# A change to a kernel

A Trainium2 kernel in Tile for eight cores. Each change is traced through the code before it is run; then its result is given, and at the end why.

## The inputs

From the reference program:

~~~python
D_MODEL = 1024
BATCH = 1
SEQ = 256
DEPTH = 1
DEC_BATCH = 1
DEC_SEQ = 512
PAST_LEN = 128
GRID_W = 64
N_MEM = 256
ATT_HEADS = 8
ATT_KV_HEADS = 2
HEAD_DIM = 64
ATT_WIDTH = ATT_HEADS * HEAD_DIM
KV_WIDTH = ATT_KV_HEADS * HEAD_DIM
Q_BLOCK = 128
ROPE_THETA = 10000.0
ROPE_AXIS_DIM = HEAD_DIM // 2
CONV_WIDTH = D_MODEL - ATT_WIDTH
CONV_KSIZE = 31
MIX_WIDTH = ATT_WIDTH + CONV_WIDTH
IN_WIDTH = ATT_WIDTH + 2 * KV_WIDTH + 2 * CONV_WIDTH
MEM_HEADS = 4
MEM_HEAD_DIM = D_MODEL // MEM_HEADS
N_GROUPS = 4
EXPERTS_PER_GROUP = 8
N_EXPERTS = N_GROUPS * EXPERTS_PER_GROUP
TOP_K = 2
D_EXPERT = 256
LN_EPS = 1e-5
RMS_EPS = 1e-6
DEEPNORM_ALPHA = (2.0 * DEPTH) ** 0.25
DEEPNORM_BETA = (8.0 * DEPTH) ** -0.25
kernel_name = 'hybrid_bidir_encoder_gqa_conformer_hmoe'
~~~

The reference program's inputs, by name, type and shape, before any split over the cores:

~~~text
x_prompt: bfloat16 [1, 256, 1024]
x_sample: bfloat16 [1, 512, 1024]
mem_prompt: bfloat16 [1, 256, 1024]
mem_sample: bfloat16 [1, 256, 1024]
ln_in_g: bfloat16 [1024]
ln_in_b: bfloat16 [1024]
ln_mem_g: bfloat16 [1024]
ln_mem_b: bfloat16 [1024]
w_in: bfloat16 [1, 1024, 1792]
q_norm_g: bfloat16 [1, 64]
k_norm_g: bfloat16 [1, 64]
conv_w: bfloat16 [1, 31, 512]
conv_b: bfloat16 [1, 512]
conv_ln_g: bfloat16 [1, 512]
conv_ln_b: bfloat16 [1, 512]
w_mix_out: bfloat16 [1, 1024, 1024]
ln1_g: bfloat16 [1, 1024]
ln1_b: bfloat16 [1, 1024]
w_cq: bfloat16 [1, 1024, 1024]
w_ck: bfloat16 [1, 1024, 1024]
w_cv: bfloat16 [1, 1024, 1024]
w_co: bfloat16 [1, 1024, 1024]
ln2_g: bfloat16 [1, 1024]
ln2_b: bfloat16 [1, 1024]
w_router_g: bfloat16 [1, 1024, 4]
b_router_g: bfloat16 [1, 4]
w_router_e: bfloat16 [1, 4, 1024, 8]
b_router_e: bfloat16 [1, 4, 8]
w_e_gate: bfloat16 [1, 32, 1024, 256]
w_e_up: bfloat16 [1, 32, 1024, 256]
w_e_down: bfloat16 [1, 32, 256, 1024]
ln3_g: bfloat16 [1, 1024]
ln3_b: bfloat16 [1, 1024]
~~~

## The kernel

This version passes the check below. Parts that the changes do not touch are left out, as marked.

~~~python
from concourse.libnrt import PhysicalAddress, get_dma_mask_from_physical, logical_to_physical_core_id
import ml_dtypes
import numpy as np
from concourse import mybir
import concourse.bass as bass
BF = mybir.dt.bfloat16
F = mybir.dt.float32
I32 = mybir.dt.int32
A = mybir.AluOpType
AF = mybir.ActivationFunctionType
X = mybir.AxisListType.X
G8 = [list(range(8))]
ALPHA = 2.0 ** 0.25
NS = 48
MW = 448
W = 158
MESH = ("core_a", "core_b", "hbm")
def input_shard_spec():
    return {
        "w_ck": (None, None, MESH),
        "w_cv": (None, None, MESH),
        "mem_prompt": (None, MESH, None),
        "mem_sample": (None, MESH, None),
    }
def _tables():
    tab = np.zeros((8, 128, 132), np.float32)
    inv = 10000.0 ** (-np.arange(0, 32, 2, dtype=np.float32) / 32)
    for c in range(8):
# ... lines 29 to 31 left out
        ang = np.concatenate([(pos // 64)[:, None] * inv, (pos % 64)[:, None] * inv], -1).astype(np.float32)
        tab[c, :, 0:64] = np.repeat(np.cos(ang), 2, axis=1)
        s = np.repeat(np.sin(ang), 2, axis=1)
        s[:, 0::2] *= -1
        tab[c, :, 64:128] = s
        tab[c, :, 128] = float(c != 0)
        tab[c, :, 129] = float(c != 7)
        tab[c, 0:32, 130] = 1.0
        tab[c, 64:128, 130] = 1.0
    cst = np.zeros((128, 480), np.float32)
    cst[:, 0:128] = np.eye(128)
    cst[:, 128:256] = np.triu(np.ones((128, 128)), 1)
    cst[:, 256:352] = np.arange(96)[None]
    cst[:, 352:480] = 1.0
    return tab, cst.astype(ml_dtypes.bfloat16)
def kernel(tc, ins, outs):
    nc = tc.nc
    V, S, Gp, T = nc.vector, nc.scalar, nc.gpsimd, nc.tensor
    pid = nc.partition_id()
    tab_np, cst_np = _tables()
    tab_d = nc.inline_tensor(tab_np, name="tab")
    cst_d = nc.inline_tensor(cst_np, name="cst")
    xp, xs = ins["x_prompt"][0], ins["x_sample"][0]
    def act(out, in_, func=AF.Identity, **kw):
        return S.activation(out, in_, func, **kw)
    def a2a(dst, src, how, pat):
        with tc.collective(replica_groups=G8, shared_outs=[dst], sems=1) as cc:
            (recv,) = cc.sems
            cc.remote_dma_broadcast_einops(dst, src, remote_sem=recv, **{how: pat})
            cc.wait_inc(recv, 16, acquire=[dst])
    import contextlib
    with contextlib.ExitStack() as es:
# ... lines 64 to 69 left out
        def bank(dt=F, tag=None):
            tag = tag or ("s" if dt is F else "t")
            return pps[tag].tile([128, 512 if dt is F else 1024], dt, tag="b", name="bk")
        def fill(n, src):
            pw = bank(tag="s")
            for _ in range(n):
                T.matmul(pw[:, 0:src.shape[1]], lhsT=wu[:, 0:128], rhs=src, start=True, stop=True)
        tctr = [0]
        def st(shape, dt, name=None):
            tctr[0] += 1
            return cp.tile(shape, dt, name=f"{name or 't'}{tctr[0]}", tag=f"{name or 't'}{tctr[0]}")
        e2_cm = tc.sbuf_pool(name="e2", bufs=1, side="right")
        e2 = e2_cm.__enter__()
        ep_cm = tc.sbuf_pool(name="ep", bufs=1)
        ep = ep_cm.__enter__()
        xa = ep.tile([128, 1024], BF, name="xa")
        xb = ep.tile([96, 1024], BF, name="xb")
        cst = cp.tile([128, 480], BF, name="cst")
        tab = cp.tile([128, 132], F, name="tab")
        vr = cp.tile([72, 128], BF, name="vr")
        cwr = cp.tile([124, 128], BF, name="cwr")
        qg = cp.tile([128, 2, 64], BF, name="qg")
        mh = cp.tile([128, 16], F, name="mh")
        V.memset(xa[32:64, :], 0.0)
        V.memset(xb[64:96, :], 0.0)
        V.memset(mh[:], -0.5)
        row = {}
        r = 0
        vecs = ["ln_in_g", "ln_in_b", "ln_mem_g", "ln_mem_b", "ln1_g", "ln1_b", "ln2_g", "ln2_b",
                "conv_ln_g", "conv_ln_b"]
        for n in vecs:
            row[n] = r
            r += 4 if n.startswith("conv") else 8
        def load_vec(eng, n):
            v = ins[n]
            v = v[0] if len(v.shape) == 2 else v
            k = v.shape[0] // 128
            eng.dma_start(out=vr[row[n]:row[n] + k, :], in_=v.rearrange("(k p) -> k p", p=128))
        wq = ep.tile([128, 8, 768], BF, name="wq")
        wc = ep.tile([128, 8, 1024], BF, name="wc")
        wck = e2.tile([128, 8, 128], BF, name="wck")
        wcv = e2.tile([128, 8, 128], BF, name="wcv")
        wm = wp.tile([128, 8, 1024], BF, name="wm")
        wcq = wp.tile([128, 8, 1024], BF, name="wcq")
        w_in = ins["w_in"][0].rearrange("(k p) n -> p k n", p=128)
        w_mix = ins["w_mix_out"][0]
        Y = nc.sync
        S.dma_start(out=xb[0:32, :], in_=ins["mem_prompt"][0])
        Y.dma_start(out=xa[64:128, :], in_=xs[bass.ds(pid * 64, 64), :])
        S.dma_start(out=xb[32:64, :], in_=ins["mem_sample"][0])
# ... lines 120 to 124 left out
        S.dma_start(out=cst[:], in_=cst_d[:, :])
        load_vec(S, vecs[0])
        load_vec(S, vecs[1])
        S.dma_start(out=cwr[:], in_=ins["conv_w"][0].rearrange("t (c p) -> (t c) p", p=128))
        Y.dma_start(out=tab[:], in_=tab_d[bass.ds(pid, 1)].rearrange("o p c -> (o p) c"))
        cvb = cp.tile([1, 512], BF, name="cvb")
        wr = cp.tile([128, 8, 36], BF, name="wr")
        br = cp.tile([1, 36], BF, name="br")
        g3 = cp.tile([128, 1024], BF, name="g3")
        b3 = cp.tile([128, 1024], BF, name="b3")
# ... lines 135 to 146 left out
        def gate(t, src):
            V.tensor_copy(t, src)
        def gate_p(t, src):
            Gp.tensor_copy(t, src)
        def loads_1():
            for t, n in ((wck, "w_ck"), (wcv, "w_cv")):
                gate(t[:, :, 0:1], kvT[:, 0:8].unsqueeze(2))
                Y.dma_start(out=t[:], in_=ins[n][0].rearrange("(k p) n -> p k n", p=128))
            gate(wm[:, :, 0:1], kvT[:, 0:8].unsqueeze(2))
            for h in range(2):
                Y.dma_start(out=wm[64 * h:64 * h + 64, 0:4, :],
                            in_=w_mix[256 * h:256 * h + 256, :].rearrange("(i d) n -> d i n", d=64))
            for i in range(4, 8, 2):
                Y.dma_start(out=wm[:, i:i + 2, :], in_=w_mix.rearrange("(k p) n -> p k n", p=128)[:, i:i + 2, :])
            gate(wcq[:, :, 0:1], kvT[:, 0:8].unsqueeze(2))
            for i in range(0, 8, 2):
                Y.dma_start(out=wcq[:, i:i + 2, :], in_=ins["w_cq"][0].rearrange("(k p) n -> p k n", p=128)[:, i:i + 2, :])
        def loads_2():
            gate_p(wr[:, :, 0:1], mkv[:, 512:520].unsqueeze(2))
            gate_p(g3[:, 0:1], mkv[:, 512:513])
            gate_p(b3[:, 0:1], mkv[:, 512:513])
            gate_p(br[0:1, 0:36], mkv[0:1, 512:548])
            Y.dma_start(out=wr[:, :, 0:4], in_=ins["w_router_g"][0].rearrange("(k p) g -> p k g", p=128))
            for g in range(4):
                Y.dma_start(out=wr[:, :, 4 + 8 * g:12 + 8 * g], in_=ins["w_router_e"][0, g].rearrange("(k p) e -> p k e", p=128))
            Y.dma_start(out=br[:, 0:4], in_=ins["b_router_g"][0:1, :])
            Y.dma_start(out=br[:, 4:36], in_=ins["b_router_e"].rearrange("o g e -> o (g e)"))
            Y.dma_start(out=g3[:], in_=ins["ln3_g"][:, :].to_broadcast([128, 1024]))
            Y.dma_start(out=b3[:], in_=ins["ln3_b"][:, :].to_broadcast([128, 1024]))
        ident, tri, iota, ones = cst[:, 0:128], cst[:, 128:256], cst[:, 256:352], cst[:, 352:480]
        identf = cp.tile([128, 128], F, name="identf")
        V.tensor_copy(identf[:], ident)
        wu = cp.tile([128, 512], BF, name="wu")
        V.memset(wu[:], 0.0)
        wu2 = cp.tile([128, 512], BF, name="wu2")
        V.memset(wu2[:], 0.0)
        def warm_after(n, src):
            S.copy(wu2[0:src.shape[0], 0:1], src)
            fill(n, wu2[:])
        warm = cp.tile([1, 2], F, name="warm")
        act(warm[:], mh[0:1, 0:2], AF.Tanh)
        vT = cp.tile([128, 32], F, name="vT")
        vT2 = cp.tile([128, 40], F, name="vT2")
        cwT = cp.tile([128, 124], F, name="cwT")
        hcl = cp.tile([128, 8], F, name="hcl")
        dg = e2.tile([128, 124, 128], BF, name="dg")
        def diag_pool(i0, i1):
            Gp.affine_select(out=dg[:, i0:i1, :], in_=cwT[:, i0:i1].unsqueeze(2).broadcast_to([128, i1 - i0, 128]),
                             pattern=[[0, i1 - i0], [-1, 128]], compare_op=A.is_equal, fill=0.0, base=0, channel_multiplier=1)
        def diag_act(i0, i1):
            for i in range(i0, i1):
                S.mul(dg[:, i, :], ident, cwT[:, i:i + 1])
        def late_vecs():
            V.tensor_copy(vT2[:], pv3[:, 32:72])
            V.tensor_scalar(out=hcl[:], in0=vT2[:, 32:40], scalar1=0.5 / ALPHA, scalar2=None, op0=A.mult)
        def vt(n, k):
            c = row[n] + k
            return vT[:, c:c + 1] if c < 32 else vT2[:, c - 32:c - 31]
        def ln_stats(halves, n, eps=1e-5, warm=0):
            p = n
            s6 = st([128, 12], F, "s6")
            for i, hf in enumerate(halves):
                V.bn_stats(out=s6[0:p, 6 * i:6 * i + 6], in_=hf)
                if warm and i == 0:
                    warm_after(warm, s6[0:p, 0:1])
            mv = st([128, 2], F, "mv")
            V.bn_aggr(out=mv[0:p, :], in_=s6[0:p, :])
            ve = st([128, 1], F, "ve")
            V.tensor_scalar(out=ve[0:p, :], in0=mv[0:p, 1:2], scalar1=eps, scalar2=None, op0=A.add)
            rs = st([128, 1], F, "rs")
            Gp.tensor_tensor(out=rs[0:p, :], in0=ve[0:p, :], in1=mh[0:p, 0:1], op=A.pow)
            return mv, rs
        def ln_apply(halves, n, dst, mv, rs):
            p = n
            nm = st([128, 1], F, "nm")
            V.scalar_tensor_tensor(out=nm[0:p, :], in0=mv[0:p, 0:1], scalar=-1.0, in1=rs[0:p, :], op0=A.mult, op1=A.mult)
            act(dst[0:p, 512:1024], halves[1], scale=rs[0:p, :], bias=nm[0:p, :])
            V.tensor_scalar(out=dst[0:p, 0:512], in0=halves[0], scalar1=mv[0:p, 0:1], scalar2=rs[0:p, :],
                            op0=A.subtract, op1=A.mult)
        def ln(halves, n, dst, eps=1e-5, warm=0):
            mv, rs = ln_stats(halves, n, eps, warm)
            if dst is not None:
                ln_apply(halves, n, dst, mv, rs)
            return mv, rs
        def tevac(i, out, in_, gname, bname, k):
            if i % 2:
                act(out, in_, scale=vt(gname, k), bias=vt(bname, k))
            else:
                V.tensor_scalar(out=out, in0=in_, scalar1=vt(gname, k), scalar2=vt(bname, k), op0=A.mult, op1=A.add)
        xha = ep.tile([128, 1024], F, name="xha")
        xhb = ep.tile([96, 1024], F, name="xhb")
        hTh = ep.tile([128, 8, 30], BF, name="hTh")
        hTa = cp.tile([128, 8, 128], BF, name="hTa")
        hT = hTa
        mT = ep.tile([128, 8, 64], BF, name="mT")
        pst = tc.manual_schedule(engines={mybir.EngineType.PE, mybir.EngineType.DVE, mybir.EngineType.Pool, mybir.EngineType.Activation})
        pst.__enter__()
        fill(18, wu[:])
        pv1, pv2 = bank(BF), bank(BF)
        T.transpose(pv1[:, 0:124], cwr[:], ident[0:124, 0:124])
        T.transpose(pv2[:, 0:32], vr[0:32, :], ident[0:32, 0:32])
        fill(10, wu[:])
        xah, xbh = [[t[:, 0:512], t[:, 512:1024]] for t in (xa, xb)]
        mva, rsa = ln_stats(xah, 128)
        ln_apply(xah, 128, xha, mva, rsa)
        mvb, rsb = ln_stats(xbh, 96)
        V.tensor_copy(vT[:], pv2[:, 0:32])
        V.tensor_scalar(out=cwT[:], in0=pv1[:, 0:124], scalar1=0.5, scalar2=None, op0=A.mult)
        diag_pool(0, 10)
        pa = [bank(tag="h"), bank(tag="h")]
        for k in range(8):
            T.transpose(pa[k // 4][:, (k % 4) * 128:(k % 4 + 1) * 128], xha[:, k * 128:(k + 1) * 128], identf[:])
        for k in (0, 4, 1, 5, 2, 6, 3, 7):
            tevac(k // 4, hT[:, k, :], pa[k // 4][:, (k % 4) * 128:(k % 4 + 1) * 128], "ln_in_g", "ln_in_b", k)
        ln_apply(xbh, 96, xhb, mvb, rsb)
        for s0, c2 in ((32, 129), (49, 128)):
            V.tensor_scalar(out=hT[:, :, s0:s0 + 15], in0=hT[:, :, s0:s0 + 15], scalar1=tab[:, c2:c2 + 1], scalar2=None, op0=A.mult)
        diag_act(20, 27)
        tA = cp.tile([128, 2, 64], F, name="tA")
        tB = cp.tile([128, 2, 32, 2], F, name="tB")
        for i in (1, 0):
            Gp.tensor_tensor(out=tA[:, i, :], in0=tab[:, 0:64], in1=qg[:, i, :], op=A.mult)
            for o in range(2):
                Gp.tensor_tensor(out=tB[:, i, :, o], in0=tab[:, 64:128].rearrange("p (i o) -> p i o", o=2)[:, :, o],
                                 in1=qg[:, i, :].rearrange("p (i o) -> p i o", o=2)[:, :, 1 - o], op=A.mult)
        diag_pool(10, 20)
        zq, zk = bank(), bank()
        for k in range(8):
            T.matmul(zk[:, 0:256], lhsT=hT[:, k, :], rhs=wq[:, k, 512:768], start=k == 0, stop=k == 7)
            T.matmul(zq[:], lhsT=hT[:, k, :], rhs=wq[:, k, 0:512], start=k == 0, stop=k == 7)
        pz = [bank(), bank(), bank(tag="h"), bank(tag="h")]
        for c in range(4):
            T.matmul(pz[c][:, 0:2 * W], lhsT=wu[0:1, 0:128], rhs=wu[0:1, 0:2 * W], start=True, stop=False, skip_group_check=True)
        def glu_in(c, k, o, n, src):
            for s in range(2):
                T.matmul(pz[c][:, s * W + o:s * W + o + n], lhsT=wc[:, k, s * 512 + c * 128:s * 512 + (c + 1) * 128], rhs=src,
                         start=False, stop=False, skip_group_check=True)
        def glu_main(k):
            for c in range(4):
                glu_in(c, k, 0, 128, hT[:, k, :])
        def rope(z, nh, ti, out_ap, nm, between=None):
            sq = ep.tile([128, nh, 64], F, name="sq" + nm, tag="rt" + nm)
            act(sq[:], z, AF.Square)
            if nh == 2:
                diag_act(27, 31)
            ss = ep.tile([128, nh], F, name="ss" + nm)
            V.reduce_sum(out=ss[:], in_=sq[:], axis=X)
            V.tensor_scalar(out=ss[:], in0=ss[:], scalar1=1.0 / 64, scalar2=1e-6, op0=A.mult, op1=A.add)
            rs = ep.tile([128, nh], F, name="rs" + nm)
            if between:
                between()
            Gp.tensor_tensor(out=rs[:], in0=ss[:], in1=mh[:, 0:nh], op=A.pow)
            zn = ep.tile([128, nh, 64], F, name="zn" + nm)
            t2 = ep.tile([128, nh, 32, 2], F, name="t2" + nm, tag="rt" + nm)
            for o in range(2):
                V.tensor_tensor(out=t2[:, :, :, o], in0=z.rearrange("p h (i o) -> p h i o", o=2)[:, :, :, 1 - o],
                                in1=tB[:, ti, :, o].unsqueeze(1).broadcast_to([128, nh, 32]), op=A.mult)
            V.tensor_tensor(out=zn[:], in0=z, in1=tA[:, ti, :].unsqueeze(1).broadcast_to([128, nh, 64]), op=A.mult)
            V.tensor_tensor(out=zn[:], in0=zn[:], in1=t2[:].rearrange("p h i o -> p h (i o)"), op=A.add)
            for h0 in range(0, nh, 4):
                n = min(nh, 4)
                dst = out_ap if nh == 2 else out_ap[:, h0 // 4]
                V.tensor_tensor(out=dst, in0=zn[:, h0:h0 + n], in1=rs[:, h0:h0 + n].unsqueeze(2).broadcast_to([128, n, 64]), op=A.mult)
            return sq, rs
        pbh = bank(tag="t")
        for k in range(8):
            T.transpose(pbh[:, k * 32:(k + 1) * 32], xhb[64:96, k * 128:(k + 1) * 128], identf[64:96, 64:96])
        glu_main(0)
        glu_main(1)
        kr = ep.tile([128, 2, 64], BF, name="kr")
        vv = ep.tile([128, 128], BF, name="vv")
        S.copy(vv[:], zk[:, 128:256])
        rope(zk[:, 0:128].rearrange("p (h d) -> p h d", d=64), 2, 1, kr[:], "k")
        hl = ep.tile([128, 8, 30], F, name="hl")
        g0, b0 = row["ln_in_g"], row["ln_in_b"]
        V.tensor_tensor(out=hl[:], in0=pbh[:, 0:256].rearrange("p (k c) -> p k c", c=32)[:, :, 0:30],
                        in1=vT[:, g0:g0 + 8].unsqueeze(2).broadcast_to([128, 8, 30]), op=A.mult)
        V.tensor_tensor(out=hTh[:], in0=hl[:], in1=vT[:, b0:b0 + 8].unsqueeze(2).broadcast_to([128, 8, 30]), op=A.add)
        for o in range(2):
            V.tensor_scalar(out=hTh[:, :, 15 * o:15 * o + 15], in0=hTh[:, :, 15 * o:15 * o + 15], scalar1=tab[:, 128 + o:129 + o],
                            scalar2=None, op0=A.mult)
        pk = bank(BF)
        T.transpose(pk[:, 128:256], vv[:], ident)
        T.transpose(pk[:, 0:128], kr[:].rearrange("p h d -> p (h d)"), ident)
        glu_main(2)
        glu_main(3)
        pbm = bank(tag="t")
        for k in range(8):
            T.transpose(pbm[:, k * 64:(k + 1) * 64], xhb[0:64, k * 128:(k + 1) * 128], identf[0:64, 0:64])
        glu_main(4)
        glu_main(5)
        for k in range(6):
            for c in range(4):
                glu_in(c, k, 128, 30, hTh[:, k, :])
        kvT = ep.tile([128, 256], BF, name="kvT")
        kva = e2.tile([128, 8, 2, 128], BF, name="kva")
        mTa = e2.tile([128, 8, 512], BF, name="mTa")
        kvav = kva[:].rearrange("p r a t -> p r (a t)")
        def mid_rope():
            V.tensor_copy(kvT[:], pk[:, 0:256])
            cc.remote_dma_broadcast_einops(kvav, kvT[:], remote_sem=r1, repeat="R p f -> S p R f")
            for k in range(8):
                tevac(k // 4, mT[:, k, :], pbm[:, k * 64:(k + 1) * 64], "ln_mem_g", "ln_mem_b", k)
            loads_1()
        with tc.collective(replica_groups=G8, shared_outs=[kvav, mTa[:]], sems=2) as cc:
            r1, r2 = cc.sems
            qs = ep.tile([128, 4, 2, 64], BF, name="qs")
            sqq, rsq = rope(zq[:].rearrange("p (h d) -> p h d", d=64), 8, 0, qs[:].rearrange("p i g d -> p g i d"), "q", mid_rope)
            cc.remote_dma_broadcast_einops(mTa[:], mT[:].rearrange("p k t -> p (k t)"), remote_sem=r2, repeat="R p f -> S p R f")
            for i in range(34, 124, 10):
                diag_pool(i, i + 10)
            diag_act(31, 34)
            cc.wait_inc(r1, 16, acquire=[kvav])
            cc.wait_inc(r2, 16, acquire=[mTa[:]])
        uT = e2.tile([128, 4, 286], BF, name="uT")
        for c in range(4):
            for k in (6, 7):
                glu_in(c, k, 0, 128, hT[:, k, :])
                glu_in(c, k, 128, 30, hTh[:, k, :])
            th = ep.tile([128, W], F, name=f"th{c}")
            act(th[:], pz[c][:, W:2 * W], AF.Tanh, scale=0.5)
            V.scalar_tensor_tensor(out=uT[:, c, 15:143], in0=th[:, 0:128], scalar=1.0, in1=pz[c][:, 0:128], op0=A.add, op1=A.mult)
            V.scalar_tensor_tensor(out=uT[:, c, :].rearrange("p (b t) -> p b t", t=143)[:, :, 0:15],
                                   in0=th[:, 128:W].rearrange("p (b t) -> p b t", t=15), scalar=1.0,
                                   in1=pz[c][:, 128:W].rearrange("p (b t) -> p b t", t=15), op0=A.add, op1=A.mult)
        pv3 = bank(BF)
        T.transpose(pv3[:, 0:72], vr[:], ident[0:72, 0:72])
        late_vecs()
        pst.__exit__(None, None, None)
        pst = tc.manual_schedule(engines={mybir.EngineType.PE})
        pst.__enter__()
        pq = bank(BF)
        for i in range(4):
            T.transpose(pq[:, i * 128:(i + 1) * 128], qs[:, i].rearrange("p g d -> p (g d)"), ident)
        qTs = e2.tile([128, 4, 64], BF, name="qTs")
        qTp = e2.tile([128, 4, 32], BF, name="qTp")
        pqv = pq[:, 0:512].rearrange("p (i t) -> p i t", t=128)
        S.copy(qTs[:], pqv[:, :, 64:128])
        V.tensor_copy(qTp[:], pqv[:, :, 0:32])
        ep_cm.__exit__(None, None, None)
        lp = es.enter_context(tc.sbuf_pool(name="lp", bufs=1, reuse_waits="tile"))
        wco = lp.tile([128, 8, 1024], BF, name="wco")
        for i in range(0, 8, 2):
            Y.dma_start(out=wco[:, i:i + 2, :], in_=ins["w_co"][0].rearrange("(k p) n -> p k n", p=128)[:, i:i + 2, :])
        vTs = e2.tile([128, 8, 64], BF, name="vTs")
        vTp = e2.tile([128, 8, 32], BF, name="vTp")
        V.tensor_copy(vTs[:], kva[:, :, 1, 64:128])
        V.tensor_copy(vTp[:], kva[:, :, 1, 0:32])
        vs = e2.tile([128, 6, 128], BF, name="vs")
        def v_rows():
            pvs = bank(BF)
            for j in range(4):
                T.transpose(pvs[:, j * 128:(j + 1) * 128], vTs[:, 2 * j:2 * j + 2, :].rearrange("p r t -> p (r t)"), ident)
            for j in range(2):
                T.transpose(pvs[:, (4 + j) * 128:(5 + j) * 128], vTp[:, 4 * j:4 * j + 4, :].rearrange("p r t -> p (r t)"), ident)
            V.tensor_copy(vs[:].rearrange("p j d -> p (j d)"), pvs[:, 0:768])
        catT = cp.tile([128, 8, 128], BF, name="catT")
# ... lines 404 to 406 left out
        def softmax(ps, n, scale, nm):
            m = st([128, 1], F, "m")
            V.reduce_max(out=m[:], in_=ps, axis=X)
            V.tensor_scalar(out=m[:], in0=m[:], scalar1=-scale, scalar2=None, op0=A.mult)
            sm = st([128, 1], F, "sm")
            P = e2.tile([128, n], BF, name="P" + nm)
            act(P[:], ps, AF.Exp, scale=scale, bias=m[:], accum_out=sm[:])
            V.reciprocal(sm[:], sm[:])
            V.tensor_scalar(out=P[:], in0=P[:], scalar1=sm[:], scalar2=None, op0=A.mult)
            return P
        U = []
# ... lines 418 to 421 left out
        def att_S(u):
            g, pr = U[u]
            sl = slice(64 * g, 64 * g + 64)
            ps = bank()
            if pr < 2:
                n = 512
                T.matmul(ps[:], lhsT=qTs[sl, 2 * pr:2 * pr + 2, :].rearrange("p i t -> p (i t)"), rhs=kva[sl, :, 0, 64:128], start=True, stop=True)
            else:
                n = 256
                T.matmul(ps[:, 0:256], lhsT=qTp[sl].rearrange("p i t -> p (i t)"), rhs=kva[sl, :, 0, 0:32], start=True, stop=True)
            uP[u] = softmax(ps[:, 0:n], n, 0.125, f"{g}{pr}")
        def att_T(u):
            g, pr = U[u]
            nj = 4 if pr < 2 else 2
            pt = bank(BF)
            for j in range(nj):
                T.transpose(pt[:, j * 128:(j + 1) * 128], uP[u][:, j * 128:(j + 1) * 128], ident)
            PT = e2.tile([128, nj * 128], BF, name=f"PT{g}{pr}")
            if pr % 2:
                S.copy(PT[:], pt[:, 0:nj * 128])
            else:
                V.tensor_copy(PT[:], pt[:, 0:nj * 128])
            uPT[u] = PT
        def att_PV(u):
            g, pr = U[u]
            sl = slice(64 * g, 64 * g + 64)
            j0, nj = (0, 4) if pr < 2 else (4, 2)
            dst = patv[sl, 2 * pr:2 * pr + 2, 64:128] if pr < 2 else patv[sl, :, 0:32]
            for j in range(nj):
                T.matmul(dst, lhsT=vs[:, j0 + j, sl], rhs=uPT[u][:, j * 128:(j + 1) * 128], start=j == 0, stop=j == nj - 1)
        mkv = e2.tile([128, 1024], BF, name="mkv")
        mvT = e2.tile([128, 512], BF, name="mvT")
        mv8 = mTa[:].rearrange("p r (k s t) -> p r k s t", k=8, s=2)
        def mem_k():
            pK = bank()
            for s in range(2):
                for k in range(8):
                    T.matmul(pK[:, s * 256:(s + 1) * 256], lhsT=wck[:, k, :], rhs=mv8[:, :, k, s, :], start=k == 0, stop=k == 7)
            V.tensor_copy(mkv[:, 0:512], pK[:])
        pV = []
        def mem_v(s):
            if s == 0:
                pV.append(bank())
            for k in range(8):
                T.matmul(pV[0][:, s * 256:(s + 1) * 256], lhsT=wcv[:, k, :], rhs=mv8[:, :, k, s, :], start=k == 0, stop=k == 7)
            if s:
                S.copy(mvT[:], pV[0][:])
        def mem_vt():
            pV2 = bank(BF)
            for j in range(4):
                T.transpose(pV2[:, j * 128:(j + 1) * 128], mvT[:, j * 128:(j + 1) * 128], ident)
            S.copy(mkv[:, 512:1024], pV2[:, 0:512])
        pc = bank(tag="h")
        def conv(i0, i1):
            if i0 == 0:
                T.matmul(pc[:], lhsT=ones[0:1, :], rhs=cvb[:], start=True, stop=False, skip_group_check=True)
            for i in range(i0, i1):
                t, c = i // 4, i % 4
                T.matmul(pc[:, c * 128:(c + 1) * 128], lhsT=uT[:, c, t:t + 128], rhs=dg[:, i, :],
                         start=False, stop=i == 123, skip_group_check=True)
        cs = cp.tile([128, 12], F, name="cs")
        xcn = e2.tile([128, 512], BF, name="xcn")
        xc = e2.tile([128, 4, 128], F, name="xc")
        thc = e2.tile([128, 4, 128], F, name="thc")
        def conv_norm():
            V.bn_stats(out=cs[:, 0:6], in_=pc[:])
            V.bn_aggr(out=cs[:, 6:8], in_=cs[:, 0:6])
            V.tensor_scalar(out=cs[:, 8:9], in0=cs[:, 7:8], scalar1=1e-5, scalar2=None, op0=A.add)
            Gp.tensor_tensor(out=cs[:, 9:10], in0=cs[:, 8:9], in1=mh[:, 0:1], op=A.pow)
            V.scalar_tensor_tensor(out=cs[:, 10:11], in0=cs[:, 6:7], scalar=-1.0, in1=cs[:, 9:10], op0=A.mult, op1=A.mult)
            act(xcn[:], pc[:], scale=cs[:, 9:10], bias=cs[:, 10:11])
        def conv_act():
            pct = [bank(BF), bank(BF)]
            for c in range(4):
                T.transpose(pct[c % 2][:, c // 2 * 128:(c // 2 + 1) * 128], xcn[:, c * 128:(c + 1) * 128], ident)
            for c in range(4):
                V.tensor_scalar(out=xc[:, c, :], in0=pct[c % 2][:, c // 2 * 128:(c // 2 + 1) * 128], scalar1=hcl[:, c:c + 1],
                                scalar2=hcl[:, 4 + c:5 + c], op0=A.mult, op1=A.add)
                act(thc[:, c, :], xc[:, c, :], AF.Tanh, scale=ALPHA)
                V.scalar_tensor_tensor(out=catT[:, 4 + c, :], in0=thc[:, c, :], scalar=1.0, in1=xc[:, c, :], op0=A.add, op1=A.mult)
        for u in range(3):
            att_S(u)
# ... lines 504 to 523 left out
        V.tensor_scalar(out=catT[:, 0:4, 64:128], in0=patv[:, :, 64:128], scalar1=1 / ALPHA, scalar2=None, op0=A.mult)
        S.mul(catT[:, 0:4, 0:32], patv[:, :, 0:32], 1 / ALPHA)
        mkva = wp.tile([128, 8, 1024], BF, name="mkva")
        a2a(mkva[:], mkv[:], "repeat", "R p f -> S p R f")
        eg = lp.tile([128, 4, 8, 256], BF, name="eg")
        eu = lp.tile([128, 4, 8, 256], BF, name="eu")
        for t in (eg, eu):
            gate_p(t[:, :, 0, 0:1], mkv[:, 512:516].unsqueeze(2))
        loads_2()
        for g in range(4):
            nc.sync.dma_start(out=eg[:, g], in_=ins["w_e_gate"][0, bass.ds(pid + 8 * g, 1)].rearrange("o (k p) n -> p (o k) n", p=128))
            nc.sync.dma_start(out=eu[:, g], in_=ins["w_e_up"][0, bass.ds(pid + 8 * g, 1)].rearrange("o (k p) n -> p (o k) n", p=128))
        def project(lT, w, resT):
            ps = [bank(tag="h"), bank(tag="h")]
            for k0 in (0, 4):
                for n in range(2):
                    for k in range(k0, k0 + 4):
                        T.matmul(ps[n][:], lhsT=lT[:, k, :], rhs=w[:, k, n * 512:(n + 1) * 512], start=k == 0, stop=k == 7,
                                 skip_group_check=True)
                    if k0 == 0:
                        for k in range(4):
                            T.matmul(ps[n][:, k * 128:(k + 1) * 128], lhsT=resT[:, 4 * n + k, :], rhs=ident, start=False, stop=False,
                                     skip_group_check=True)
            return ps
        def norm_T(ps, gname, bname, nm):
            xh = cp.tile([128, 1024], BF, name="xh" + nm)
            ln([ps[0][:], ps[1][:]], 128, xh, eps=1e-5 / ALPHA ** 2, warm=9)
            hTn = cp.tile([128, 8, 128], BF, name="hT" + nm)
            pt = [bank(BF), bank(BF)]
            for k in range(8):
                T.transpose(pt[k % 2][:, k // 2 * 128:(k // 2 + 1) * 128], xh[:, k * 128:(k + 1) * 128], ident)
            for k in range(8):
                tevac(k, hTn[:, k, :], pt[k % 2][:, k // 2 * 128:(k // 2 + 1) * 128], gname, bname, k)
            return xh, hTn, hTn
        e2_cm.__exit__(None, None, None)
        lp2 = es.enter_context(tc.sbuf_pool(name="lp2", bufs=1, reuse_waits="tile"))
        ed = lp2.tile([128, 4, 2, 1024], BF, name="ed")
# ... lines 561 to 564 left out
        qc = cp.tile([128, 8, 128], BF, name="qc")
        for hh in range(2):
            pq = bank()
            for m in range(4):
                mm = hh * 4 + m
                for k in range(8):
                    T.matmul(pq[:, m * 128:(m + 1) * 128], lhsT=wcq[:, k, mm * 128:(mm + 1) * 128], rhs=h1T[:, k, :],
                             start=k == 0, stop=k == 7)
            if hh:
                S.copy(qc[:, 4:8, :].rearrange("p m t -> p (m t)"), pq[:])
            else:
                V.tensor_copy(qc[:, 0:4, :].rearrange("p m t -> p (m t)"), pq[:])
        Kv = mkva[:, :, 0:512].rearrange("p r (s m) -> p r s m", s=2)
        Vv = mkva[:, :, 512:1024].rearrange("p r (s j d) -> p r s j d", s=2, j=2)
        xoT = cp.tile([128, 8, 128], BF, name="xoT")
# ... lines 580 to 583 left out
        for ti in range(3):
# ... lines 585 to 598 left out
            P = cp.tile([128, 256], BF, name=f"Pc{ti}")
            act(P[:], ps[:, 0:256], AF.Exp, scale=1.0 / 16, bias=m[:], accum_out=sm[:])
            V.reciprocal(sm[:], sm[:])
            V.tensor_scalar(out=P[:], in0=P[:], scalar1=sm[:], scalar2=None, op0=A.mult)
            xP.append(P)
        fill(4, wu[:])
        for ti in range(3):
            units, s, t0 = xu[ti]
            P = xP[ti]
            pt = bank(BF)
            for j in range(2):
                T.transpose(pt[:, j * 128:(j + 1) * 128], P[:, j * 128:(j + 1) * 128], ident)
            PT = cp.tile([128, 256], BF, name=f"PTc{ti}")
            V.tensor_copy(PT[:], pt[:, 0:256])
            fill(1, wu[:])
            for h, p0, n in units:
                for dh in range(2):
                    c = 2 * h + dh
                    for j in range(2):
                        T.matmul(pxv[c // 4][:, c % 4, t0:t0 + n], lhsT=Vv[:, c, s, j, :],
                                 rhs=PT[:, j * 128 + p0:j * 128 + p0 + n], start=j == 0, stop=j == 1)
        fill(3, wu[:])
        for i in range(2):
            V.tensor_scalar(out=xoT[:, 4 * i:4 * i + 4, 64:128], in0=pxv[i][:, :, 64:128], scalar1=1 / ALPHA, scalar2=None, op0=A.mult)
# ... lines 623 to 631 left out
        T.matmul(pl[:, 0:36], lhsT=ones[0:1, :], rhs=br[:], start=False, stop=True)
        fill(6, wu[:])
        gm = cp.tile([128, 4], F, name="gm")
        V.reduce_max(out=gm[:, 0:1], in_=pl[:, 0:4], axis=X)
        V.tensor_scalar(out=gm[:, 1:2], in0=gm[:, 0:1], scalar1=-1.0, scalar2=None, op0=A.mult)
        eg4 = cp.tile([128, 4], F, name="eg4")
        act(eg4[:], pl[:, 0:4], AF.Exp, bias=gm[:, 1:2], accum_out=gm[:, 2:3])
        oh = cp.tile([128, 4], F, name="oh")
        V.tensor_scalar(out=oh[:], in0=pl[:, 0:4], scalar1=gm[:, 0:1], scalar2=None, op0=A.is_ge)
        em = cp.tile([128, 4, 8], F, name="em")
        V.tensor_tensor(out=em[:], in0=pl[:, 4:36].rearrange("p (g e) -> p g e", e=8),
                        in1=oh[:].unsqueeze(2).broadcast_to([128, 4, 8]), op=A.mult)
        el = cp.tile([128, 8], F, name="el")
        V.reduce_sum(out=el[:], in_=em[:].rearrange("p g e -> p e g"), axis=X)
        t8 = cp.tile([128, 8], F, name="t8")
        V.max(out=t8[:], in_=el[:])
        nv = cp.tile([128, 4], F, name="nv")
        V.tensor_scalar(out=nv[:, 0:1], in0=t8[:, 0:1], scalar1=-1.0, scalar2=None, op0=A.mult)
        ee = cp.tile([128, 8], F, name="ee")
        act(ee[:], el[:], AF.Exp, bias=nv[:, 0:1])
        M = cp.tile([128, 8], F, name="M")
        V.tensor_scalar(out=M[:], in0=el[:], scalar1=t8[:, 1:2], scalar2=tab[:, 130:131], op0=A.is_ge, op1=A.mult)
        Mb = cp.tile([128, 8], BF, name="Mb")
        V.tensor_copy(Mb[:], M[:])
        pp8 = bank()
        T.matmul(pp8[:, 0:8], lhsT=tri, rhs=Mb[:], start=True, stop=True)
        T.matmul(pp8[:, 8:16], lhsT=ones, rhs=Mb[:], start=True, stop=True)
        fill(3, wu[:])
        pos = cp.tile([128, 8], F, name="pos")
        V.tensor_scalar(out=pos[:], in0=M[:], scalar1=-1000.0, scalar2=1000.0, op0=A.mult, op1=A.add)
        V.tensor_tensor(out=pos[:], in0=pos[:], in1=pp8[:, 0:8], op=A.add)
        sel = [cp.tile([128, 8, NS], BF, name=f"sel{i}") for i in range(2)]
        def mksel(i):
            V.tensor_tensor(out=sel[i][:], in0=iota[:, i * NS:(i + 1) * NS].unsqueeze(1).broadcast_to([128, 8, NS]),
                            in1=pos[:].unsqueeze(2).broadcast_to([128, 8, NS]), op=A.is_equal)
        mksel(0)
        cnt = cp.tile([128, 1], F, name="cnt")
        V.reduce_max(out=cnt[:], in_=pp8[:, 8:16], axis=X)
        gid = cp.tile([128, 4], F, name="gid")
        gidb = cp.tile([128, 128], BF, name="gidb")
        V.tensor_tensor(out=gid[:], in0=oh[:], in1=iota[:, 0:4], op=A.mult)
        gidr = cp.tile([128, 1], F, name="gidr")
        V.reduce_sum(out=gidr[:], in_=gid[:], axis=X)
        V.tensor_scalar(out=gidb[:], in0=ones, scalar1=gidr[:], scalar2=None, op0=A.mult)
        def moe_pass(i, yr, pool, mid=None):
            msg = pool.tile([128, 8, MW], BF, name=f"msg{i}", tag="m_msg")
            selv = sel[i][:].rearrange("p r c -> p (r c)")
            V.memset(msg[:, :, 9 * NS:MW], 0.0)
            V.tensor_copy(msg[:, :, 9 * NS:9 * NS + 1], cnt[:].unsqueeze(1).broadcast_to([128, 8, 1]))
            for k in range(9):
                pg = bank(tag="sh"[k % 2])
# ... lines 683 to 686 left out
                if k < 8:
                    tevac(k, o, pgv, "ln2_g", "ln2_b", k)
                else:
                    V.tensor_copy(o, pgv)
            if i == 0:
                fill(10, msg[:, 0, 0:MW])
                pst.__exit__(None, None, None)
            rm = pool.tile([128, 8, MW], BF, name=f"rm{i}", tag=f"m_rm{i}")
            a2a(rm[:], msg[:], "rearrange", "R p S f -> S p R f")
            rmv = rm[:, :, 0:9 * NS].rearrange("p r (k j c) -> p k j r c", k=9, j=3)
            gd = pool.tile([128, 3, 8, 16], BF, name=f"gd{i}")
            V.tensor_copy(gd[:], rmv[:, 8])
            gdf = gd[:].rearrange("p j r c -> p (j r c)")
            H = pool.tile([128, 4, 2, 384], BF, name=f"H{i}", tag=f"m_H{i}")
            if mid:
                mid(rm, 0)
            for e in range(4):
                if mid and e == 2:
                    mid(rm, 1)
                for f in range(2):
# ... lines 707 to 710 left out
                    th = pool.tile([128, 384], F, name=f"th{i}{e}{f}", tag=f"mth{i}{f}")
                    act(th[:], p1[:, 0:384], AF.Tanh, scale=0.5)
                    V.scalar_tensor_tensor(out=th[:], in0=th[:], scalar=1.0, in1=p1[:, 0:384], op0=A.add, op1=A.mult)
                    um = pool.tile([128, 384], F, name=f"um{i}{e}{f}", tag=f"mum{i}{f}")
                    V.scalar_tensor_tensor(out=um[:], in0=gdf, scalar=float(e), in1=p2[:, 0:384], op0=A.is_equal, op1=A.mult)
                    V.tensor_tensor(out=H[:, e, f, :], in0=th[:], in1=um[:], op=A.mult)
            y = pool.tile([128, 3, 1024], BF, name=f"y{i}", tag=f"m_y{i}")
            with tc.collective(replica_groups=G8, shared_outs=[yr[:, j] for j in range(3)], sems=3) as cc:
                for j in range(3):
                    for n in range(2):
# ... lines 721 to 725 left out
                        if n:
                            S.copy(y[:, j, n * 512:(n + 1) * 512], py[:])
                        else:
                            V.tensor_copy(y[:, j, n * 512:(n + 1) * 512], py[:])
                    cc.remote_dma_broadcast_einops(yr[:, j], y[:, j], remote_sem=cc.sems[j], rearrange="R (S c) f -> S (R c) f")
                if i == 0:
                    fill(3, y[:, 2, 512:1024])
                for j in range(3):
                    cc.wait_inc(cc.sems[j], 16, acquire=[yr[:, j]])
            return rm
        yr = [fp.tile([128, 3, 1024], BF, name=f"yr{i}") for i in range(2)]
        oall = fp.tile([128, 2, 7, 512], BF, name="oall")
        ex = fp.tile([128, 1024], BF, name="ex")
        V.memset(ex[:], 0.0)
        state = {}
        def mid(rm, ph):
            if ph == 0:
                fl = cp.tile([1, 1], F, name="fl")
                fi = cp.tile([1, 1], I32, name="fi")
# ... lines 745 to 747 left out
                wt = cp.tile([128, 8], F, name="wt")
                V.scalar_tensor_tensor(out=wt[:], in0=ee[:], scalar=1.0, in1=M[:], op0=A.mult, op1=A.mult)
                dn = cp.tile([128, 2], F, name="dn")
# ... lines 751 to 755 left out
                swT = [mp.tile([128, 3, 128], BF, name=f"swT{i}") for i in range(2)]
                for i in range(2):
                    sw = mp.tile([128, 3, 8, 16], BF, name=f"sw{i}")
# ... lines 759 to 788 left out
        of = fp.tile([128, 512], F, name="of")
        ob = [fp.tile([128, 512], BF, name=f"ob{n}") for n in range(2)]
# ... lines 791 to 822 left out
~~~

## The check

Each version is built for the chip and then run in the instruction-level simulator with its race detector on. The run must end, and the outputs must be finite and agree with the reference within bounds. A version can fail by a data race, a semaphore race, a deadlock, NaN or inf, wrong values, a read of memory that it has not written, or a refusal by the build. The simulator fills memory that was never written with NaN and refuses most reads of bytes that still belong to an earlier tile. Tile gives a tile its slot at its first write; tiles of one tag take their slots in the order in which the code first writes them, while other ready work may be reordered; a deadlock over slots is found when the kernel is built. The race detector takes semaphore waits and drains, with what follows from them, as order. Queue order serves between TensorE's matmuls and transposes, except in the row-tile case below; on another engine it does not order a compute instruction's write after an earlier compute instruction's read, whatever the distance. It also counts as data races, when nothing orders them, two engines on one PSUM bank and 32-partition quadrant, reads included; two matmuls from different row tiles of one tiling mode into one bank and quadrant; and two Pool instructions in which different Q7 cores both read or both write the same 16 partitions, the cores being counted from each operand's start partition. A wait on an engine's compute instruction covers its earlier compute instructions. Most reads of SBUF or PSUM bytes last written under another tensor's name are refused, padding included.

## Change 1, to the kernel above

~~~diff
--- before.py
+++ after.py
@@ -198,6 +198,7 @@
                 S.mul(dg[:, i, :], ident, cwT[:, i:i + 1])
         def late_vecs():
             V.tensor_copy(vT2[:], pv3[:, 32:72])
+            V.tensor_copy(vT[:, 16:32], pv3[:, 16:32])
             V.tensor_scalar(out=hcl[:], in0=vT2[:, 32:40], scalar1=0.5 / ALPHA, scalar2=None, op0=A.mult)
         def vt(n, k):
             c = row[n] + k
@@ -242,25 +243,23 @@
         pst = tc.manual_schedule(engines={mybir.EngineType.PE, mybir.EngineType.DVE, mybir.EngineType.Pool, mybir.EngineType.Activation})
         pst.__enter__()
         fill(18, wu[:])
-        pv1, pv2 = bank(BF), bank(BF)
-        T.transpose(pv1[:, 0:124], cwr[:], ident[0:124, 0:124])
-        T.transpose(pv2[:, 0:32], vr[0:32, :], ident[0:32, 0:32])
-        fill(10, wu[:])
+        pv2 = bank(BF)
+        T.transpose(pv2[:, 0:16], vr[0:16, :], ident[0:16, 0:16])
         xah, xbh = [[t[:, 0:512], t[:, 512:1024]] for t in (xa, xb)]
         mva, rsa = ln_stats(xah, 128)
         ln_apply(xah, 128, xha, mva, rsa)
+        V.tensor_copy(vT[:, 0:16], pv2[:, 0:16])
         mvb, rsb = ln_stats(xbh, 96)
-        V.tensor_copy(vT[:], pv2[:, 0:32])
-        V.tensor_scalar(out=cwT[:], in0=pv1[:, 0:124], scalar1=0.5, scalar2=None, op0=A.mult)
-        diag_pool(0, 10)
         pa = [bank(tag="h"), bank(tag="h")]
         for k in range(8):
             T.transpose(pa[k // 4][:, (k % 4) * 128:(k % 4 + 1) * 128], xha[:, k * 128:(k + 1) * 128], identf[:])
+        pv1 = bank(BF)
+        T.transpose(pv1[:, 0:124], cwr[:], ident[0:124, 0:124])
+        fill(4, wu[:])
         for k in (0, 4, 1, 5, 2, 6, 3, 7):
             tevac(k // 4, hT[:, k, :], pa[k // 4][:, (k % 4) * 128:(k % 4 + 1) * 128], "ln_in_g", "ln_in_b", k)
+        V.tensor_scalar(out=cwT[:], in0=pv1[:, 0:124], scalar1=0.5, scalar2=None, op0=A.mult)
         ln_apply(xbh, 96, xhb, mvb, rsb)
-        for s0, c2 in ((32, 129), (49, 128)):
-            V.tensor_scalar(out=hT[:, :, s0:s0 + 15], in0=hT[:, :, s0:s0 + 15], scalar1=tab[:, c2:c2 + 1], scalar2=None, op0=A.mult)
         diag_act(20, 27)
         tA = cp.tile([128, 2, 64], F, name="tA")
         tB = cp.tile([128, 2, 32, 2], F, name="tB")
@@ -269,11 +268,14 @@
             for o in range(2):
                 Gp.tensor_tensor(out=tB[:, i, :, o], in0=tab[:, 64:128].rearrange("p (i o) -> p i o", o=2)[:, :, o],
                                  in1=qg[:, i, :].rearrange("p (i o) -> p i o", o=2)[:, :, 1 - o], op=A.mult)
+        diag_pool(0, 10)
         diag_pool(10, 20)
         zq, zk = bank(), bank()
         for k in range(8):
             T.matmul(zk[:, 0:256], lhsT=hT[:, k, :], rhs=wq[:, k, 512:768], start=k == 0, stop=k == 7)
             T.matmul(zq[:], lhsT=hT[:, k, :], rhs=wq[:, k, 0:512], start=k == 0, stop=k == 7)
+        for s0, c2 in ((32, 129), (49, 128)):
+            V.tensor_scalar(out=hT[:, :, s0:s0 + 15], in0=hT[:, :, s0:s0 + 15], scalar1=tab[:, c2:c2 + 1], scalar2=None, op0=A.mult)
         pz = [bank(), bank(), bank(tag="h"), bank(tag="h")]
         for c in range(4):
             T.matmul(pz[c][:, 0:2 * W], lhsT=wu[0:1, 0:128], rhs=wu[0:1, 0:2 * W], start=True, stop=False, skip_group_check=True)
@@ -287,8 +289,8 @@
         def rope(z, nh, ti, out_ap, nm, between=None):
             sq = ep.tile([128, nh, 64], F, name="sq" + nm, tag="rt" + nm)
             act(sq[:], z, AF.Square)
-            if nh == 2:
-                diag_act(27, 31)
+            if nh == 8:
+                diag_act(27, 34)
             ss = ep.tile([128, nh], F, name="ss" + nm)
             V.reduce_sum(out=ss[:], in_=sq[:], axis=X)
             V.tensor_scalar(out=ss[:], in0=ss[:], scalar1=1.0 / 64, scalar2=1e-6, op0=A.mult, op1=A.add)
@@ -317,27 +319,13 @@
         vv = ep.tile([128, 128], BF, name="vv")
         S.copy(vv[:], zk[:, 128:256])
         rope(zk[:, 0:128].rearrange("p (h d) -> p h d", d=64), 2, 1, kr[:], "k")
-        hl = ep.tile([128, 8, 30], F, name="hl")
-        g0, b0 = row["ln_in_g"], row["ln_in_b"]
-        V.tensor_tensor(out=hl[:], in0=pbh[:, 0:256].rearrange("p (k c) -> p k c", c=32)[:, :, 0:30],
-                        in1=vT[:, g0:g0 + 8].unsqueeze(2).broadcast_to([128, 8, 30]), op=A.mult)
-        V.tensor_tensor(out=hTh[:], in0=hl[:], in1=vT[:, b0:b0 + 8].unsqueeze(2).broadcast_to([128, 8, 30]), op=A.add)
-        for o in range(2):
-            V.tensor_scalar(out=hTh[:, :, 15 * o:15 * o + 15], in0=hTh[:, :, 15 * o:15 * o + 15], scalar1=tab[:, 128 + o:129 + o],
-                            scalar2=None, op0=A.mult)
         pk = bank(BF)
         T.transpose(pk[:, 128:256], vv[:], ident)
         T.transpose(pk[:, 0:128], kr[:].rearrange("p h d -> p (h d)"), ident)
         glu_main(2)
         glu_main(3)
-        pbm = bank(tag="t")
-        for k in range(8):
-            T.transpose(pbm[:, k * 64:(k + 1) * 64], xhb[0:64, k * 128:(k + 1) * 128], identf[0:64, 0:64])
         glu_main(4)
         glu_main(5)
-        for k in range(6):
-            for c in range(4):
-                glu_in(c, k, 128, 30, hTh[:, k, :])
         kvT = ep.tile([128, 256], BF, name="kvT")
         kva = e2.tile([128, 8, 2, 128], BF, name="kva")
         mTa = e2.tile([128, 8, 512], BF, name="mTa")
@@ -345,44 +333,57 @@
         def mid_rope():
             V.tensor_copy(kvT[:], pk[:, 0:256])
             cc.remote_dma_broadcast_einops(kvav, kvT[:], remote_sem=r1, repeat="R p f -> S p R f")
-            for k in range(8):
-                tevac(k // 4, mT[:, k, :], pbm[:, k * 64:(k + 1) * 64], "ln_mem_g", "ln_mem_b", k)
-            loads_1()
+            hl = ep.tile([128, 8, 30], F, name="hl")
+            g0, b0 = row["ln_in_g"], row["ln_in_b"]
+            V.tensor_tensor(out=hl[:], in0=pbh[:, 0:256].rearrange("p (k c) -> p k c", c=32)[:, :, 0:30],
+                            in1=vT[:, g0:g0 + 8].unsqueeze(2).broadcast_to([128, 8, 30]), op=A.mult)
+            V.tensor_tensor(out=hTh[:], in0=hl[:], in1=vT[:, b0:b0 + 8].unsqueeze(2).broadcast_to([128, 8, 30]), op=A.add)
+            for o in range(2):
+                V.tensor_scalar(out=hTh[:, :, 15 * o:15 * o + 15], in0=hTh[:, :, 15 * o:15 * o + 15], scalar1=tab[:, 128 + o:129 + o],
+                                scalar2=None, op0=A.mult)
         with tc.collective(replica_groups=G8, shared_outs=[kvav, mTa[:]], sems=2) as cc:
             r1, r2 = cc.sems
             qs = ep.tile([128, 4, 2, 64], BF, name="qs")
             sqq, rsq = rope(zq[:].rearrange("p (h d) -> p h d", d=64), 8, 0, qs[:].rearrange("p i g d -> p g i d"), "q", mid_rope)
+            loads_1()
+            for i in range(34, 64, 10):
+                diag_pool(i, i + 10)
+            uT = e2.tile([128, 4, 286], BF, name="uT")
+            glu_main(6)
+            glu_main(7)
+            for c in range(4):
+                for k in range(8):
+                    glu_in(c, k, 128, 30, hTh[:, k, :])
+                th = ep.tile([128, W], F, name=f"th{c}")
+                act(th[:], pz[c][:, W:2 * W], AF.Tanh, scale=0.5)
+                V.scalar_tensor_tensor(out=uT[:, c, 15:143], in0=th[:, 0:128], scalar=1.0, in1=pz[c][:, 0:128], op0=A.add, op1=A.mult)
+                V.scalar_tensor_tensor(out=uT[:, c, :].rearrange("p (b t) -> p b t", t=143)[:, :, 0:15],
+                                       in0=th[:, 128:W].rearrange("p (b t) -> p b t", t=15), scalar=1.0,
+                                       in1=pz[c][:, 128:W].rearrange("p (b t) -> p b t", t=15), op0=A.add, op1=A.mult)
+            pv3 = bank(BF)
+            T.transpose(pv3[:, 0:72], vr[:], ident[0:72, 0:72])
+            late_vecs()
+            pq = bank(BF)
+            for i in range(4):
+                T.transpose(pq[:, i * 128:(i + 1) * 128], qs[:, i].rearrange("p g d -> p (g d)"), ident)
+            qTs = e2.tile([128, 4, 64], BF, name="qTs")
+            qTp = e2.tile([128, 4, 32], BF, name="qTp")
+            pqv = pq[:, 0:512].rearrange("p (i t) -> p i t", t=128)
+            S.copy(qTs[:], pqv[:, :, 64:128])
+            V.tensor_copy(qTp[:], pqv[:, :, 0:32])
+            pbm = bank(tag="t")
+            for k in range(8):
+                T.transpose(pbm[:, k * 64:(k + 1) * 64], xhb[0:64, k * 128:(k + 1) * 128], identf[0:64, 0:64])
+            for k in range(8):
+                act(mT[:, k, :], pbm[:, k * 64:(k + 1) * 64], scale=vt("ln_mem_g", k), bias=vt("ln_mem_b", k))
             cc.remote_dma_broadcast_einops(mTa[:], mT[:].rearrange("p k t -> p (k t)"), remote_sem=r2, repeat="R p f -> S p R f")
-            for i in range(34, 124, 10):
+            for i in range(64, 124, 10):
                 diag_pool(i, i + 10)
-            diag_act(31, 34)
             cc.wait_inc(r1, 16, acquire=[kvav])
             cc.wait_inc(r2, 16, acquire=[mTa[:]])
-        uT = e2.tile([128, 4, 286], BF, name="uT")
-        for c in range(4):
-            for k in (6, 7):
-                glu_in(c, k, 0, 128, hT[:, k, :])
-                glu_in(c, k, 128, 30, hTh[:, k, :])
-            th = ep.tile([128, W], F, name=f"th{c}")
-            act(th[:], pz[c][:, W:2 * W], AF.Tanh, scale=0.5)
-            V.scalar_tensor_tensor(out=uT[:, c, 15:143], in0=th[:, 0:128], scalar=1.0, in1=pz[c][:, 0:128], op0=A.add, op1=A.mult)
-            V.scalar_tensor_tensor(out=uT[:, c, :].rearrange("p (b t) -> p b t", t=143)[:, :, 0:15],
-                                   in0=th[:, 128:W].rearrange("p (b t) -> p b t", t=15), scalar=1.0,
-                                   in1=pz[c][:, 128:W].rearrange("p (b t) -> p b t", t=15), op0=A.add, op1=A.mult)
-        pv3 = bank(BF)
-        T.transpose(pv3[:, 0:72], vr[:], ident[0:72, 0:72])
-        late_vecs()
         pst.__exit__(None, None, None)
         pst = tc.manual_schedule(engines={mybir.EngineType.PE})
         pst.__enter__()
-        pq = bank(BF)
-        for i in range(4):
-            T.transpose(pq[:, i * 128:(i + 1) * 128], qs[:, i].rearrange("p g d -> p (g d)"), ident)
-        qTs = e2.tile([128, 4, 64], BF, name="qTs")
-        qTp = e2.tile([128, 4, 32], BF, name="qTp")
-        pqv = pq[:, 0:512].rearrange("p (i t) -> p i t", t=128)
-        S.copy(qTs[:], pqv[:, :, 64:128])
-        V.tensor_copy(qTp[:], pqv[:, :, 0:32])
         ep_cm.__exit__(None, None, None)
         lp = es.enter_context(tc.sbuf_pool(name="lp", bufs=1, reuse_waits="tile"))
         wco = lp.tile([128, 8, 1024], BF, name="wco")
~~~

### Trace

1. Hunks in order.
 - `late_vecs`: adds `V.tensor_copy(vT[:, 16:32], pv3[:, 16:32])`.
 - Prologue: `pv2` shrinks to 16 rows of `vr`, and `vT[:, 0:16]` is copied earlier. `pv1` ("t") is allocated after the `pa` transposes. `fill(10)` becomes a later `fill(4)`, `cwT` moves after the tevacs, and the `hT` mask leaves.
 - `diag_pool(0, 10)` moves after `tA`/`tB`; the `hT` mask returns after the `zk`/`zq` matmuls.
 - `rope`: `diag_act(27, 34)` at `nh == 8` replaces `diag_act(27, 31)` at `nh == 2`.
 - `hl`/`hTh` move into `mid_rope`. `pbm`, halo `glu_in`, `loads_1`, `uT`, `pv3`, `pq`, `qTs`, `qTp` and `mT` move into the collective. Remaining diagonals are split 34..64 and 64..124.

2. `vT` columns. Row starts are `ln_in_g` 0, `ln_in_b` 8, `ln_mem_g` 16, `ln_mem_b` 24, `ln1_g` 32. The `hT` tevacs use columns 0..7 and 8..15, and `hl` uses `vT[:, g0:g0 + 8]` and `b0 = 8`; all are covered by `vT[:, 0:16]`. Does anything read 16..31 before `late_vecs`? The only user of `ln_mem_*` is `act(mT[:, k, :], ...)`, which now follows `late_vecs()`. For k=0 it reads columns 16 and 24, for k=7 columns 23 and 31. `pv3[:, 0:72]` is written whole by the transpose just ahead, and it includes 16..31. No unwritten read arises here.

3. Operands of the small transpose. `T.transpose(pv2[:, 0:16], vr[0:16, :], ident[0:16, 0:16])` contracts 16 partitions and writes 128 partitions by 16 BF columns. The count is even and the run starts on a word, so the PSUM page's transpose pairing keeps every element in place. `load_vec(S, vecs[0])` and `load_vec(S, vecs[1])` fill rows 0..15 in printed lines. The operand is legal.

4. Mask on `hT` after q/k. Does q/k computed on unmasked columns 32..46 and 49..63 change a result? `qTs` takes 64:128 and `qTp` 0:32 of `pqv`. `att_S` reads `kva[..., 64:128]` and `kva[..., 0:32]`; `vTs` and `vTp` take the same ranges. Columns 32..63 therefore reach no attention unit, and each token column is independent in these matmuls and in rope. The convolution does need the mask: `glu_main(0)` follows it in program order, so Tile gives it a read-after-write wait. The mask's write after the PE reads of `zk`/`zq` is a tracked write-after-read across engines.

5. Slots of tag "t". The pool sizes are in left-out lines; `zq`, `zk`, `pz[0]`, `pz[1]` live together imply four "s", and `pz[2]`, `pz[3]` two "h", leaving at most two "t" of eight banks. First writes now run `pv2, pv1, pbh, pk, pv3, pq, pbm`. With two slots:
 - `pbh` needs `pv2` free: its reader is the `vT[:, 0:16]` copy, earlier in the code.
 - `pk` needs `pv1` free: its reader is the `cwT` scale, earlier.
 - `pv3` needs `pk` or `pbh` free: their readers are the `kvT` copy and then `hl` in `mid_rope`, both earlier.
 - `pq` needs the other of these two free, `pbh`: its reader is `hl` in `mid_rope`, earlier.
 - `pbm` needs `pv3` free: its readers are in `late_vecs`, earlier.

 Every release precedes its acquisition in code order, so no slot cycle forms.

6. Tags "s" and "h". `fill(18)`, `fill(4)`, `zk`, `zq`, `pz[0]`, `pz[1]`: each fill opens one `pw`, so two short-lived banks precede the four long ones, as with `fill(10)`. In "h", `pa` is finished by the tevacs before `pz[2]` and `pz[3]`. `pc` is first written after the `pz` readers.

7. Engine cycles inside the collective. PE, DVE, Pool and ACT are held in code order there. Pool: kv broadcast, `pow`, diagonals 34..63, then the `mTa` send, which needs `mT`. ACT's `mT` needs `pbm` (PE) and `late_vecs` (DVE). PE's `pq` needs `qs`, whose DVE multiply needs the earlier Pool `pow`. Nothing among these needs a later Pool item or the final `wait_inc`; readers of `kva` and `mTa` come after the block. The send on one core needs no data received from another core, so no cross-core cycle through received data appears either.

8. `pz` accumulation. The initial start matmul zeroes columns 0..315 and sets their bits. `glu_main(0)` to `glu_main(7)` add k=0..7 to columns 0..127 of each half; the halo loop adds k=0..7 at offset 128. Counts: before, 0..5 plus (6, 7) for both; now the same eight each, once. No other start lands in those banks. `act(th)` for `pz[c]` follows its last halo matmul. All eight `hTh` planes are written in `mid_rope`, ahead of the first halo matmul.

9. PSUM engine pairs. `pq` is read by `S.copy(qTs...)` and `V.tensor_copy(qTp...)`, two engines on one bank; reads against reads count. Tile serialises any same-bank pair of two engines within a tensor, so they get a wait. `pz[c]` has ACT then DVE, joined by `th` too. `pbm` is read by ACT alone, `pv3` by DVE alone, and `pa` is split by bank through `k // 4`. `pbm` (rows 0..63) and `pbh` (rows 64..95) come from different row tiles, but a tile's own transposes share one row tile, and reuse of a slot waits for the DVE reads between.

10. Diagonals. Pool 0..9 and 10..19; ACT 20..26 and 27..33; Pool 34, 44, 54 up to 63, then 64 to 114 up to 123. All 124 are written once. `cwT` is written before `diag_act(20, 27)` and before `diag_pool(0, 10)`. Pool operands all start at partition 0, so each core keeps its own 16 partitions.

11. Loads and lifetimes. `loads_1` reads `kvT`, written in `mid_rope` before it. `xhb` is read by `pbm` and `mT` by the send, both before `ep_cm.__exit__`. `uT`, `qTs` and `qTp` stay in `e2`, and `hl` stays in `ep`, with unchanged shapes; space does not grow. PE work in a collective is already present around `y` in `moe_pass`, where `fill(3, y[:, 2, 512:1024])` is printed.

12. Weighing. No fault was found. The riskiest new access is the late `vT[:, 16:32]`, closed by `late_vecs()` standing before the `mT` activations; next is the late `hT` mask, closed by the column ranges 0:32 and 64:128. A residual doubt is how the collective takes the larger body. The forecast is a pass.

Verdict before the run: it passes the check (chance of passing: 88 in 100).

### Result

The version passed the check.

## Why change 1 passed

A near version read memory that it had not written, or went out of bounds:

~~~text
concourse.bass_interp.WorkerFailure: Worker process crashed during simulation: 1 (exit code 1), 2 (exit code 1), 3 (exit code 1), 4 (exit code 1), 5 (exit code 1), 6 (exit code 1), 7 (exit code 1), 8 (exit code 1)
Worker 1 raised RuntimeError: Attempt to read data for sbuf tensor hTh_191 (id: 36) accessed memory that's uninitialized
(The other workers' errors are in this exception's `raised`, and on stderr.)
~~~

From that version to this one:

~~~diff
--- before.py
+++ after.py
@@ -327,7 +327,4 @@
         glu_main(4)
         glu_main(5)
-        for k in range(6):
-            for c in range(4):
-                glu_in(c, k, 128, 30, hTh[:, k, :])
         kvT = ep.tile([128, 256], BF, name="kvT")
         kva = e2.tile([128, 8, 2, 128], BF, name="kva")
@@ -353,7 +350,8 @@
                 diag_pool(i, i + 10)
             uT = e2.tile([128, 4, 286], BF, name="uT")
+            glu_main(6)
+            glu_main(7)
             for c in range(4):
-                for k in (6, 7):
-                    glu_in(c, k, 0, 128, hT[:, k, :])
+                for k in range(8):
                     glu_in(c, k, 128, 30, hTh[:, k, :])
                 th = ep.tile([128, W], F, name=f"th{c}")
~~~

The place that broke in the near version was the halo tile `hTh`. This change moves its writes, the `hl` multiply, the add and the two edge masks, out of the straight prologue into `mid_rope()`, which runs only when the second `rope(...)` calls `between()` inside the collective.

Every read must therefore stand after that call, because a read traced ahead of the first write finds bytes never filled. That rule comes from the stated check and the message.

The version that passed has one halo loop, `for k in range(8): glu_in(c, k, 128, 30, hTh[:, k, :])`, after `sqq, rsq = rope(..., "q", mid_rope)`, so all eight planes are written first.

The near version still had `for k in range(6)` with `glu_in(c, k, 128, 30, hTh[:, k, :])` straight after `glu_main(5)`, ahead of the collective, and only planes 6 and 7 in it. Its message names the tensor: "sbuf tensor hTh_191 ... accessed memory that's uninitialized".

Deleting that loop and widening the later one from `(6, 7)` to `range(8)` closes it. `glu_main(6)` and `glu_main(7)` keep the main columns complete, so each `pz` half receives k = 0..7 once at both offsets.

On a chip. No chip run of this version is shown, and a pass in the simulator leaves that open.

The trace in hindsight. Step 8 decided it: "All eight `hTh` planes are written in `mid_rope`, ahead of the first halo matmul". It also recounted the `pz` sums, 0..7 at each offset, correctly. Step 1 is wrong in one place: `loads_1` and the `mT` writes were already inside the collective, through `mid_rope`, and move later in it. Step 12 ranked the late `vT[:, 16:32]` and the `hT` mask as riskiest, while the near run shows the moved `hTh` write was the edge that broke. The result settles the doubt over the larger collective body, for the simulator only. Step 5 rests on pool sizes in left-out lines, with a bound drawn from the four live "s" banks. Step 2 needs the remaining rows of `vr`, whose loads are not all printed. Step 7 takes the sends to sit on Pool, which no printed line states.

To carry over. When a tile's writes move into a callback such as `mid_rope`, find where the callback is called and check that every reader, including each part of a split loop, stands after that call.
